# A change to a kernel

A Trainium2 kernel in raw Bass. Each change is traced through the code before it is run; then its result is given, and at the end why.

## The inputs

From the reference program:

~~~python
D_MODEL = 1024
BATCH = 1
SEQ = 1024
DEPTH = 1
MEM_LEN = 256
ROPE_THETA = 10000.0
MAX_POS_OFFSET = 1024
RET_HEADS = 4
RET_DK = 64
RET_DV = 64
RET_CHUNK = 128
RET_W = RET_HEADS * RET_DV
SGU_GROUPS = 4
SGU_DIM = 64
SGU_CHUNK = 128
SGU_W = SGU_GROUPS * SGU_DIM
MLA_HEADS = 8
MLA_Q_RANK = 256
MLA_KV_RANK = 128
MLA_NOPE = 64
MLA_ROPE = 32
MLA_V = 64
MLA_W = MLA_HEADS * MLA_V
ATTN_BLOCK = 128
D_MIX = RET_W + SGU_W + MLA_W
IN_COLS = 4 * RET_W + 2 * SGU_W + MLA_Q_RANK + MLA_KV_RANK + MLA_ROPE
XA_HEADS = 4
XA_DIM = 128
XA_W = XA_HEADS * XA_DIM
N_EXPERTS = 16
N_GROUPS = 4
EXPERTS_PER_GROUP = N_EXPERTS // N_GROUPS
TOP_K = 2
D_EXPERT = 256
DEEPNORM_ALPHA = (2 * DEPTH) ** 0.25
DEEPNORM_BETA = (8 * DEPTH) ** -0.25
LN_EPS = 1e-5
kernel_name = 'hybrid_retention_sgu_mla_moe'
~~~

The reference program's inputs, by name, type and shape:

~~~text
x: float32 [1, 1024, 1024]
mem: float32 [1, 256, 1024]
positions: int32 [1, 1024]
w_in: float32 [1, 1024, 1952]
w_out: float32 [1, 1024, 1024]
sgu_ln_g: float32 [1, 256]
sgu_ln_b: float32 [1, 256]
sgu_w: float32 [1, 4, 128, 128]
sgu_b: float32 [1, 4, 128]
mla_q_norm_g: float32 [1, 256]
mla_w_uq: float32 [1, 256, 768]
mla_kv_norm_g: float32 [1, 128]
mla_w_ukv: float32 [1, 128, 1024]
xa_wq: float32 [1, 1024, 512]
xa_wk: float32 [1, 1024, 512]
xa_wv: float32 [1, 1024, 512]
xa_wo: float32 [1, 512, 1024]
ln_mix_g: float32 [1, 1024]
ln_mix_b: float32 [1, 1024]
ln_xa_g: float32 [1, 1024]
ln_xa_b: float32 [1, 1024]
ln_moe_g: float32 [1, 1024]
ln_moe_b: float32 [1, 1024]
router_w: float32 [1024, 16]
router_bias: float32 [16]
expert_w_gate: float32 [1, 16, 1024, 256]
expert_w_up: float32 [1, 16, 1024, 256]
expert_w_down: float32 [1, 16, 256, 1024]
~~~

## The kernel

This version passes the check below. Parts that the changes do not touch are left out, as marked.

~~~python
import math
import concourse.bass as bass
import numpy as np
from concourse import mybir
f32 = mybir.dt.float32
f32r = mybir.dt.float32r
i32 = mybir.dt.int32
bf16 = mybir.dt.bfloat16
ACT = mybir.ActivationFunctionType
ALU = mybir.AluOpType
AX = mybir.AxisListType
P = 128
S, D = 1024, 1024
NT = S // P
KD = D // P
MEM = 256
RH, RD = 4, 64
# ... lines 18 to 26 left out
NE, NG, EG, DE = 16, 4, 4, 256
# ... lines 28 to 33 stand in the diff
MLA_SCALE = MQ ** -0.5
# ... lines 35 to 40 left out
C_ID, C_MASK, C_DEC, C_QDEC, C_INNER, C_ST, C_FREQ, C_TRI = 0, 128, 256, 768, 1024, 1280, 1282, 1346
# ... lines 42 to 44 left out
def constants():
# ... lines 46 to 50 left out
    for h in range(RH):
# ... lines 52 to 55 left out
        rows = slice(RD * (h % 2), RD * (h % 2) + RD)
# ... lines 57 to 66 left out
    def at(name, kib, shape, dt=f32):
        return nc.alloc_sbuf_tensor_at(name, shape, dt, offset=SBUF_BASE + int(kib * 1024))
    return at
def over(ap, shape):
    return ap.broadcast_to(shape)
def project(nc, k):
    at, A = k.at, k.dram
# ... lines 74 to 88 left out
    mv = at("mv", 205.625, [P, 2])
    rs = at("rs", 205.75, [P, 2])
    halfs = at("halfs", 205.875, [P, 2])
    junk = at("junk", 205.9375, [P, 256])
# ... lines 93 to 112 left out
    with nc.psum_tensor("unit_ps", [P, 4, 512], f32) as ps, \
# ... lines 114 to 219 left out
            def link(ins):
                chain[0] += 1
                ins.then_inc(dve_chain, 1)
                dve.wait_ge(dve_chain, chain[0])
# ... lines 224 to 310 left out
            def link(ins):
                chain[0] += 1
                ins.then_inc(pool_chain, 1)
                pool.wait_ge(pool_chain, chain[0])
# ... lines 315 to 327 left out
def prepare(nc, k):
    at, A, cst = k.at, k.dram, k.cst
# ... lines 330 to 344 left out
    on = at("ret_on", 99, [P, RH, RD])
    ident = cst[:, C_ID:C_ID + P]
# ... lines 347 to 374 left out
    with nc.psum_tensor("banks2", [P, 8, 512], f32) as ps, \
# ... lines 376 to 480 left out
        def _(dve):
            chain = [0]
            def link(ins):
                chain[0] += 1
                ins.then_inc(dve_chain, 1)
                dve.wait_ge(dve_chain, chain[0])
            dve.memset(state[:], 0.0).then_inc(state_zeroed, 1)
            for t in range(NT):
# ... lines 489 to 525 left out
                for h in range(RH):
                    r = slice(RD * (h % 2), RD * (h % 2) + RD)
                    blk = ps[r, 6, (h // 2) * P + RD * (h % 2):(h // 2) * P + RD * (h % 2) + RD]
                    st = state[r, h // 2, r]
# ... lines 530 to 542 left out
            def link(ins):
                chain[0] += 1
                ins.then_inc(pool_chain, 1)
                pool.wait_ge(pool_chain, chain[0])
# ... lines 547 to 557 left out
def attend(nc, k):
    at, A, cst = k.at, k.dram, k.cst
    prob = at("prob", 12, [P, 2, 2, 4 * P])
    probT = at("prob_T", 20, [P, 2, 2, 4 * P])
# ... lines 562 to 569 stand in the diff
    max_ready = k.sem("max_ready")
# ... lines 571 to 576 left out
    dve_chain, zeroed = k.sem("chain3"), k.sem("zeroed")
    with nc.psum_tensor("s_ps", [P, 2, 2, 512], f32) as sps, \
            nc.psum_tensor("t_ps", [P, 2, 512], f32) as tps, \
            nc.psum_tensor("o_ps", [P, 2, 512], f32) as ops, \
            nc.Block() as block:
        @block.sync
# ... lines 583 to 593 stand in the diff
        @block.tensor
# ... lines 595 to 654 left out
        def _(dve):
            chain = [0]
            def link(ins):
                chain[0] += 1
                ins.then_inc(dve_chain, 1)
                dve.wait_ge(dve_chain, chain[0])
# ... lines 661 to 666 left out
            for u in range(len(units) + 1):
# ... lines 668 to 679 left out
                if u >= 1:
# ... lines 681 to 685 left out
                    dve.tensor_copy(probT[:, v % 2, 0, 0:(z - a) * P], tps[:, 0, 0:(z - a) * P]).then_inc(pT_copied, 1)
                    if units[v][0] and v == units.index((units[v][0], 0)) + 1:
                        take(units[v][0] - 1)
            take(NT - 1)
# ... lines 690 to 696 stand in the diff
    mlo = at("mixT_lo", 20, [P, 2, KD, P], f32r)
    wraw = k.w_out_raw
    whi = at("wo_hi", 105, [P, KD, D], f32r)
    wlo = at("wo_lo", 137, [P, KD, D], f32r)
    g = at("ln1_g", 62, [P, D])
    b = at("ln1_b", 66, [P, D])
    st = at("ln1_st", 201.5, [P, 2, 6])
    mv = at("ln1_mv", 201.625, [P, 2, 2])
    rs = at("ln1_rs", 201.75, [P, 2])
    half = at("ln1_half", 201.875, [P, 1])
    ident = cst[:, C_ID:C_ID + P]
    x1 = k.x1
    tmp = at("ln1_tmp", 202, [P, D])
# ... lines 710 to 713 left out
    loaded = k.sem("x_gains_loaded")
    w_hi, w_lo = k.sem("wo_hi_done"), k.sem("wo_lo_done")
    mix_t, m_hi, m_lo = k.sem("mix_t"), k.sem("mix_hi"), k.sem("mix_lo")
    summed, taken = k.sem("mix_summed"), k.sem("mix_taken")
    var_ready, rstd_ready = k.sem("ln1_var"), k.sem("ln1_rstd")
    dve_chain, pool_chain = k.sem("chain4"), k.sem("pool_chain4")
    with nc.psum_tensor("mixT_ps", [P, 2, 2, 512], f32) as tps, \
            nc.psum_tensor("mix_acc", [P, 2, 2, 512], f32) as acc, \
            nc.Block() as block:
# ... lines 723 to 729 stand in the diff
# ... lines 730 to 737 left out
        def _(pe):
# ... lines 739 to 747 left out
            for t in range(NT):
# ... lines 749 to 753 left out
                for s in range(KD):
                    if t == 0:
                        pe.wait_ge(w_lo, s + 1)
                    hi, lo = mhi[:, t % 2, s, :], mlo[:, t % 2, s, :]
# ... lines 758 to 787 left out
        def _(dve):
            chain = [0]
            def link(ins):
                chain[0] += 1
                ins.then_inc(dve_chain, 1)
                dve.wait_ge(dve_chain, chain[0])
            def rest(t):
                dve.wait_ge(m_hi, t + 1)
                dve.tensor_tensor(mlo[:, t % 2].rearrange("p s c -> p (s c)"), tps[:, t % 2].rearrange("p j c -> p (j c)"),
# ... lines 797 to 804 stand in the diff
                dve.tensor_tensor(wlo[:, s, :], wraw[:, s, :], whi[:, s, :].bitcast(f32), ALU.subtract).then_inc(w_lo, 1)
            dve.wait_ge(loaded, 160)
            for t in range(NT):
# ... lines 808 to 814 stand in the diff
                    last = dve.bn_stats(st[:, j, :], x1[:, t, 512 * j:512 * j + 512])
                link(last)
                dve.bn_aggr(mv[:, t % 2, :], st[:].rearrange("p j c -> p (j c)")).then_inc(var_ready, 1)
# ... lines 818 to 829 left out
            def link(ins):
                chain[0] += 1
                ins.then_inc(pool_chain, 1)
                pool.wait_ge(pool_chain, chain[0])
# ... lines 834 to 838 left out
def cross_attend(nc, k):
    at, A, cst = k.at, k.dram, k.cst
# ... lines 841 to 851 left out
    rw = at("router_w", 70, [P, KD, NE])
    tmp = at("ln2_tmp", 81, [P, D])
    rawo = at("xwo_raw", 89, [P, XH, D])
    v_sum, v_taken = k.sem("xv_sum"), k.sem("xv_taken")
    o_loaded, w_hi, w_lo = k.sem("xwo_loaded"), k.sem("xwo_hi_done"), k.sem("xwo_lo_done")
    rw_loaded, x2_t, x2_copied, logit = (k.sem(n) for n in ("rw_loaded", "x2_t", "x2_copied", "logit"))
    st = at("ln2_st", 201.5, [P, 2, 6])
    mv = at("ln2_mv", 201.625, [P, 2, 2])
    rs = at("ln2_rs", 201.75, [P, 2])
    half = at("ln2_half", 201.875, [P, 1])
    nmx = at("xneg_max", 202, [P, XH])
    rsum = at("xrow_sum", 202.0625, [P, XH])
    rinv = at("xrow_inv", 202.125, [P, XH])
    rb = at("router_bias", 24, [P, NE])
# ... lines 866 to 873 left out
    gate = at("gate", 27.75, [P, NT, NE])
    fits = at("fits", 28.25, [P, NT, NE])
    val = at("slot_val", 28.75, [P, NT, NE])
    beats = at("beats", 50, [P, EG, NT * NG, EG])
    gbeats = at("group_beats", 52, [P, NG, NT, NG])
    gsum = at("group_sum", 52.5, [P, NT, NG])
    best = at("best_group", 52.625, [P, NT, NG])
    sel_b = at("selected_b", 52.75, [P, NT, NE], bf16)
    over_cap = at("over_cap", 53, [P, NT, NE])
    den = at("gate_den", 53.5, [P, NT])
# ... lines 884 to 895 stand in the diff
    loaded = k.sem("gains6_loaded")
# ... lines 897 to 901 left out
    summed, taken = k.sem("xsummed"), k.sem("xtaken")
    var_ready, rstd_ready = k.sem("ln2_var"), k.sem("ln2_rstd")
    x2_made = k.sem("x2_made")
    dve_chain, pool_chain = k.sem("chain6"), k.sem("pool_chain6")
    flat = "p j c -> p (j c)"
    BATCHES = [(0, 4), (4, 6), (6, 8)]
    with nc.psum_tensor("x_tps", [P, 2, 512], f32) as tps, nc.psum_tensor("x_qps", [P, 512], f32) as qps, \
            nc.psum_tensor("x_sps", [P, 2, 512], f32) as sps, nc.psum_tensor("x_ops", [P, 512], f32) as ops, \
            nc.psum_tensor("x_acc", [P, 2, 512], f32) as acc, nc.Block(no_gpsimd_drain=True) as block:
# ... lines 911 to 1111 left out
        def _(dve):
            chain = [0]
            def link(ins):
                chain[0] += 1
                ins.then_inc(dve_chain, 1)
                dve.wait_ge(dve_chain, chain[0])
            def x_rest(t):
                dve.wait_ge(x_hi, t + 1)
                dve.tensor_tensor(xlo[:].rearrange(flat), tps[:].rearrange(flat), xhi[:].rearrange(flat).bitcast(f32), ALU.subtract)\
# ... lines 1121 to 1127 stand in the diff
                link(last)
                dve.bn_aggr(mv[:, t % 2, :], st[:].rearrange(flat)).then_inc(var_ready, 1)
            def norm(t):
# ... lines 1131 to 1138 stand in the diff
                for j in range(4):
                    if j < 3:
                        last = dve.tensor_tensor(b[:, j, :, j + 1:4], over(v[:, :, j:j + 1], [P, n, 3 - j]), v[:, :, j + 1:4], ALU.is_ge)
                    if j:
                        last = dve.tensor_tensor(b[:, j, :, 0:j], over(v[:, :, j:j + 1], [P, n, j]), v[:, :, 0:j], ALU.is_gt)
                link(last)
                link(dve.tensor_reduce(out, b.rearrange("p j n i -> p n i j"), AX.X, ALU.add))
            def rank_experts(n):
                lo, hi = BATCHES[n]
# ... lines 1148 to 1159 left out
            def choose(n):
                lo, hi = BATCHES[n]
# ... lines 1162 to 1164 left out
                link(dve.tensor_tensor(sel[:, t, :].rearrange("p t (g e) -> p (t g) e", e=EG), rank[:, t].rearrange("p t g e -> p (t g) e"),
                                       over(best[:, t, :].rearrange("p t g -> p (t g)")[:, :, None], [P, NG * (hi - lo), EG]), ALU.mult))
                dve.tensor_copy(sel_b[:, t, :], sel[:, t, :]).then_inc(chosen, 1)
                link(dve.tensor_tensor(gate[:, t, :], sel[:, t, :], score[:, t, :], ALU.mult))
# ... lines 1169 to 1176 stand in the diff
                dve.wait_ge(placed, n + 1)
                at_row = sps[:, n % 2, 0:NE * (hi - lo)].rearrange("p (t e) -> p t e", e=NE)
                dve.scalar_tensor_tensor(fits[:, t, :], at_row, float(CAP) + 0.5, sel[:, t, :], ALU.is_lt, ALU.mult)
                link(dve.tensor_tensor(val[:, t, :], at_row, over(base[:].rearrange("p g e -> p (g e)")[:, None, :], [P, hi - lo, NE]), ALU.add))
                link(dve.tensor_tensor(val[:, t, :], val[:, t, :], fits[:, t, :], ALU.mult))
                dve.tensor_reduce(code[:, t, 0], val[:, t, :], AX.X, ALU.max)
# ... lines 1183 to 1201 stand in the diff
            x_rest(0)
            take_values(0)
            for t in range(NT + 1):
# ... lines 1205 to 1223 left out
                if t == 0:
# ... lines 1225 to 1227 left out
                    for s in range(XH):
                        dve.wait_ge(w_hi, s + 1)
                        dve.tensor_tensor(k.xwo_lo[:, s, :], rawo[:, s, :], k.xwo_hi[:, s, :].bitcast(f32), ALU.subtract).then_inc(w_lo, 1)
# ... lines 1231 to 1235 left out
                    rank_experts(0)
# ... lines 1237 to 1255 stand in the diff
        def _(pool):
            chain = [0]
            def link(ins):
# ... lines 1259 to 1299 stand in the diff
    hh = at("h", 143, [P, 2, CAP])
# ... lines 1301 to 1307 stand in the diff
    nmean = at("z_neg_mean", 149.59375, [P, 2])
    sq = at("z_squares", 149.625, [P, 2])
    rs = at("z_rstd", 149.65625, [P, 2])
# ... lines 1311 to 1320 stand in the diff
    ysum, z_made, z_stored, held, held_sp = (k.sem(x) for x in ("y_sum", "z_made", "z_stored", "held", "held_sp"))
# ... lines 1322 to 1326 left out
    BANK = [0, 1, 2, 0]
# ... lines 1328 to 1333 left out
    with nc.psum_tensor("rowsT_ps", [P, 3, 512], f32) as tps, nc.psum_tensor("h_ps", [P, 2, 512], f32) as hps, \
            nc.psum_tensor("y_ps", [P, 3, 512], f32) as yps, nc.Block(no_gpsimd_drain=True) as block:
        @block.sync
        def _(sp):
            k.any_over["sp"] = sp.value_load(k.over_flag[0:1, 0:1], min_val=0, max_val=2 * S)
            def hold(sem, value):
                sp.wait_ge(sem, value)
# ... lines 1341 to 1355 stand in the diff
                    sp.dma_start(dn_raw[:], A["w_dn"][bass.ds(n(1, 1), 1)].rearrange("a s p n -> p (a s) n")).then_inc(dn_loaded, 16)
                if not isinstance(e, int):
                    hold(gsum, n(2, 2))
                    sp.dma_start(gate_up[:, b], A["w_gu"][bass.ds(n(1, 2), 1)].rearrange("a s p n -> p (a s) n")).then_inc(gu_loaded[b], 16)
                hold(z_stored, n(32, 128))
                for c in range(2):
                    hold(z_made, n(4, 2 * c + 6))
                    sp.dma_start(k.z_dram[bass.ds(n(CAP, c * P), ROWS[c]), :], z[c][:]).then_inc(z_stored, 16)
# ... lines 1364 to 1367 left out
        def _(pool):
            k.any_over["pool"] = pool.value_load(k.over_flag[0:1, 0:1], min_val=0, max_val=2 * S)
# ... lines 1370 to 1412 stand in the diff
                hold(var_made, n(1, 1))
                hold(out_made, n(2, 2))
                pool.tensor_tensor(rs[:], sq[:], half[:], ALU.pow).then_inc(rstd_made, 1)
                for c in range(2):
                    hold(out_made, n(2, c + 3))
                    pool.indirect_dma_start(A["out"], bass.IndirectOffsetOnAxis(ap=ids[0:ROWS[c], b, c, 1:2], axis=0), o[c][:], None,
                                            bounds_check=S - 1, oob_is_err=False).then_inc(out_scattered, 16)
# ... lines 1420 to 1422 left out
            pool.wait_ge(z_stored, 32 * NE + 128)
        @block.tensor
        def _(pe):
            k.any_over["pe"] = pe.value_load(k.over_flag[0:1, 0:1], min_val=0, max_val=2 * S)
# ... lines 1427 to 1435 stand in the diff
                pe.wait_ge(x_done, n(1, 1))
# ... lines 1437 to 1446 left out
                def down(u, f):
                    c, j = UNITS[u]
                    w = 2 * f + j
                    hi, lo = (t[:, f, c * P:c * P + ROWS[c]] for t in (hhi, hlo))
# ... lines 1451 to 1467 left out
        def _(act):
            k.any_over["act"] = act.value_load(k.over_flag[0:1, 0:1], min_val=0, max_val=2 * S)
            def rows_over():
                for j in range(2):
                    act.activation(xT[:, 4 * j:4 * j + 4, 0:P], tps[:, j, :].rearrange("p (s c) -> p s c", c=P), ACT.Copy)
                act.activation(xT[:, :, P:CAP], tps[:, 2, 0:KD * B1].rearrange("p (s c) -> p s c", c=B1), ACT.Copy).then_inc(x_done, 1)
            def split_down(b):
# ... lines 1475 to 1480 stand in the diff
            rows_over()
            def step(n, h, e, b, last):
                for m in range(2):
                    act.wait_ge(gsum, n(2, m + 1))
                    act.wait_ge(hmul, n(2, m + 1))
                    act.activation(act_g[:, m, :], hps[:, m, 0:CAP], ACT.Silu).then_inc(silu, 1)
# ... lines 1487 to 1496 left out
                for c in range(2):
                    act.wait_ge(mean_made, n(2, c + 1))
                    act.wait_ge(rstd_made, n(1, 1))
                    act.activation(junk[0:ROWS[c], :], z[c][:], ACT.Square, bias=nmean[0:ROWS[c], c:c + 1], accum_out=sq[0:ROWS[c], c:c + 1]).then_inc(squared, 1)
# ... lines 1501 to 1503 left out
        def _(dve):
            k.any_over["dve"] = dve.value_load(k.over_flag[0:1, 0:1], min_val=0, max_val=2 * S)
            def split_down(b, n):
                for s in range(4):
                    dve.wait_ge(dn_hi_done, n(4, s + 1))
                    dve.tensor_tensor(dn_lo[:, b, s, :], dn_raw[:, s, :], dn_hi[:, b, s, :].bitcast(f32), ALU.subtract).then_inc(dn_lo_done, 1)
            def put_out(n):
                dve.wait_ge(rstd_made, n(1, 1))
                dve.wait_ge(out_free, n(1, 1))
# ... lines 1513 to 1523 stand in the diff
                    dve.tensor_tensor(hh[:, m, :], act_g[:, m, :], hps[:, m, CAP:2 * CAP], ALU.mult).then_inc(hmul, 1)
                    dve.wait_ge(hhi_done, n(2, m + 1))
                    dve.tensor_tensor(hlo[:, m, :], hh[:, m, :], hhi[:, m, :].bitcast(f32), ALU.subtract).then_inc(hlo_done, 1)
                put_out(n)
                dve.wait_ge(weight_read, n(1, 1))
                dve.wait_ge(low_gathered[b], h(32, 32))
                dve.wait_ge(z_stored, n(32, 128))
# ... lines 1531 to 1537 stand in the diff
                    dve.wait_ge(z_made, n(4, 2 * c + 6))
                    dve.scalar_tensor_tensor(nmean[r, c:c + 1], zsum[r, c, 0:1], zsum[r, c, 1:2], share[r, :], ALU.add, ALU.mult).then_inc(mean_made, 1)
                for c in range(2):
                    r = slice(0, ROWS[c])
                    dve.wait_ge(mean_made, n(2, c + 1))
                    dve.wait_ge(out_made, n(2, c + 1))
                    dve.scalar_tensor_tensor(tmp[c][:], z[c][:], nmean[r, c:c + 1], g[r, :], ALU.add, ALU.mult).then_inc(centred, 1)
                if not last:
                    split_down(1 - b, lambda a, c: n(a, a + c))
                dve.wait_ge(centred, n(2, 2))
            steps(dve, step)
            put_out(lambda a, c: NE * a + c)
def overflow(nc, k):
    at, A, cst = k.at, k.dram, k.cst
# ... lines 1552 to 1555 left out
    gate = at("ov_gate", 72, [P, 2, P])
    hid = at("ov_hidden", 73, [P, 2, P])
    wgt = at("ov_weight", 74, [P, 1])
    ysb = at("ov_y", 76, [P, D])
    ident = cst[:, C_ID:C_ID + P]
    x2 = k.x1
# ... lines 1562 to 1567 left out
    tmp = at("ov_ln_tmp", 88, [P, D])
    st, mv, rs, half = at("ov_st", 92, [P, 2, 6]), at("ov_mv", 92.125, [P, 2]), at("ov_rs", 92.25, [P, 1]), at("ov_half", 92.375, [P, 1])
    gathered, gains, half_made = k.sem("ov_gathered"), k.sem("ov_gains"), k.sem("ov_half_made")
    chain, var_made, out_made, stored = k.sem("ov_chain"), k.sem("ov_var_made"), k.sem("ov_out_made"), k.sem("ov_stored")
# ... lines 1572 to 1578 left out
    with nc.psum_tensor("ovT_ps", [P, 2, 512], f32) as tps, nc.psum_tensor("ov_h_ps", [P, 512], f32) as hps, \
            nc.psum_tensor("ov_y_ps", [P, 2, 512], f32) as yps, nc.Block(no_gpsimd_drain=True) as block:
        @block.sync
        def _(sp):
            with sp.If(k.any_over["sp"] > 0):
                def expert(e):
                    sp.wait_ge(w_used, e + 1)
                    sp.dma_start(gu[:], A["w_gu"][bass.ds(e, 1)].rearrange("a s p n -> p (a s) n")).then_inc(w_loaded, 16)
                    sp.dma_start(dn[:], A["w_dn"][bass.ds(e, 1)].rearrange("a s p n -> p (a s) n")).then_inc(w_loaded, 16)
                sp.dma_start(g[:], over(A["ln_moe_g"], [P, D])).then_inc(gains, 16)
                sp.dma_start(b_[:], over(A["ln_moe_b"], [P, D])).then_inc(gains, 16)
                sp.sem_inc(w_used, 1)
# ... lines 1591 to 1597 stand in the diff
            with pool.If(k.any_over["pool"] > 0):
# ... lines 1599 to 1605 stand in the diff
                    pool.wait_ge(var_made, t + 1)
                    pool.tensor_tensor(rs[:], mv[:, 1:2], half[:], ALU.pow).then_inc(rstd_made, 1)
# ... lines 1608 to 1646 left out
        def _(dve):
            with dve.If(k.any_over["dve"] > 0):
# ... lines 1649 to 1653 left out
                def tile(n, e, t):
                    dve.wait_ge(y_out, n + 1)
                    dve.tensor_copy(xs[:], xT[:, bass.ds(t, 1)].rearrange("p t s c -> p (t s) c")).then_inc(staged, 1)
                    dve.tensor_copy(wgt[:], k.comb_over[:, bass.ds(t, 1), bass.ds(e, 1)].rearrange("p t e -> p (t e)")).then_inc(weighted, 1)
                    dve.wait_ge(silu, n + 1)
# ... lines 1659 to 1665 stand in the diff
                over_all(dve, lambda e: None, tile)
# ... lines 1667 to 1673 stand in the diff
                    dve.wait_ge(chain, 4 * t + 1)
                    dve.bn_aggr(mv[:], st[:].rearrange("p j c -> p (j c)")).then_inc(chain, 1)
                    dve.wait_ge(chain, 4 * t + 2)
                    dve.tensor_scalar(mv[:, 1:2], mv[:, 1:2], EPS / ALPHA ** 2, None, ALU.add).then_inc(var_made, 1)
                    dve.scalar_tensor_tensor(tmp[:], x, mv[:, 0:1], g[:], ALU.subtract, ALU.mult).then_inc(chain, 1)
# ... lines 1679 to 1683 left out
def program(nc, A, upto=99):
    k = Shared()
    k.dram = A
    k.at = at = placer(nc)
    k.sem = nc.alloc_semaphore
# ... lines 1689 to 1706 left out
    k.wukv = at("w_ukv", 198, [P, 2 * MW])
# ... lines 1708 to 1733 stand in the diff
        def sem(name):
            used.append(nc.alloc_semaphore(name))
            return used[-1]
        k.sem = sem
# ... lines 1738 to 1781 left out
~~~

## The check

Each version is built for the chip and then run in the instruction-level simulator with its race detector on. The run must end, and the outputs must be finite and agree with the reference within bounds. A version can fail by a data race, a semaphore race, a deadlock, NaN or inf, wrong values, a read of memory that it has not written, or a refusal by the build. The simulator fills memory that was never written with NaN and refuses most reads of bytes that still belong to an earlier tile. The race detector takes semaphore waits and drains, with what follows from them, as order. Queue order serves between TensorE's matmuls and transposes, except in the row-tile case below; on another engine it does not order a compute instruction's write after an earlier compute instruction's read, whatever the distance. It also counts as data races, when nothing orders them, two engines on one PSUM bank and 32-partition quadrant, reads included; two matmuls from different row tiles of one tiling mode into one bank and quadrant; and two Pool instructions in which different Q7 cores both read or both write the same 16 partitions, the cores being counted from each operand's start partition. A wait on an engine's compute instruction covers its earlier compute instructions. Most reads of SBUF or PSUM bytes last written under another tensor's name are refused, padding included.

## Change 1, to the kernel above

~~~diff
--- before.py
+++ after.py
@@ -28,6 +28,8 @@
 CAP = 176
 SLOTS = NE * CAP
 NOWHERE = 65535
+ROW = D + NE + 4
+R_HIGH, R_LOW = D + NE, D + NE + 1
 RUN = [g * EG + e for e in range(EG) for g in range(NG)]
 EPS = 1e-5
 ALPHA = 2.0 ** 0.25
@@ -562,8 +564,7 @@
     nmx = at("neg_max", 28, [P, 2, 2])
     rsum = at("row_sum", 28.0625, [P, NT, MH])
     rinv = at("row_inv", 28.5, [P, NT, MH])
-    zeros = at("zeros", 185, [P, D])
-    no_info = at("no_info", 189, [P, (SLOTS // P) * 4])
+    zeros = at("zeros", 185, [P, ROW])
     ident = cst[:, C_ID:C_ID + P]
     units = [(i, h) for i in range(NT) for h in range(0, MH, 2 if i < 4 else 1)]
     scored = k.sem("scored")
@@ -583,11 +584,10 @@
         def _(sp):
             for s in range(KD):
                 sp.dma_start(k.w_out_raw[:, s, :], A["w_out"][s * P:(s + 1) * P, :]).then_inc(k.w_out_loaded, 16)
-            sp.wait_ge(zeroed, 2)
+            sp.wait_ge(zeroed, 1)
             for t in range(SLOTS // P):
                 sp.dma_start(k.xs_dram[t * P:(t + 1) * P, :], zeros[:]).then_inc(k.rows_zeroed, 16)
-                sp.dma_start(k.z_dram[t * P:(t + 1) * P, :], zeros[:]).then_inc(k.rows_zeroed, 16)
-            sp.dma_start(k.info_dram.rearrange("(p r) c -> p (r c)", p=P), no_info[:]).then_inc(k.rows_zeroed, 16)
+                sp.dma_start(k.z_dram[t * P:(t + 1) * P, :], zeros[:, 0:D]).then_inc(k.rows_zeroed, 16)
         def parts(u):
             i, h = units[u]
             return [(h, 0, i + 1), (h + 1, 0, i + 1)] if i < 4 else [(h, 0, 4), (h, 4, i + 1)]
@@ -690,7 +690,6 @@
         @block.gpsimd
         def _(pool):
             pool.memset(zeros[:], 0.0).then_inc(zeroed, 1)
-            pool.memset(no_info[:].bitcast(i32), NOWHERE).then_inc(zeroed, 1)
 def mix_out(nc, k):
     at, A, cst = k.at, k.dram, k.cst
     mhi = at("mixT_hi", 12, [P, 2, KD, P], f32r)
@@ -723,7 +722,7 @@
         @block.sync
         def _(sp):
             for t in range(NT):
-                sp.dma_start(x1[:, t, :], A["x"][t * P:(t + 1) * P, :]).then_inc(loaded, 16)
+                sp.dma_start(x1[:, t, 0:D], A["x"][t * P:(t + 1) * P, :]).then_inc(loaded, 16)
             sp.dma_start(g[:], over(A["ln_mix_g"], [P, D])).then_inc(loaded, 16)
             sp.dma_start(b[:], over(A["ln_mix_b"], [P, D])).then_inc(loaded, 16)
             sp.wait_ge(w_lo, KD)
@@ -797,8 +796,8 @@
                                   mhi[:, t % 2].rearrange("p s c -> p (s c)").bitcast(f32), ALU.subtract).then_inc(m_lo, 1)
             def norm(t):
                 dve.wait_ge(rstd_ready, t + 1)
-                link(dve.scalar_tensor_tensor(tmp[:], x1[:, t, :], mv[:, t % 2, 0:1], g[:], ALU.subtract, ALU.mult))
-                link(dve.scalar_tensor_tensor(x1[:, t, :], tmp[:], rs[:, t % 2:t % 2 + 1], b[:], ALU.mult, ALU.add))
+                link(dve.scalar_tensor_tensor(tmp[:], x1[:, t, 0:D], mv[:, t % 2, 0:1], g[:], ALU.subtract, ALU.mult))
+                link(dve.scalar_tensor_tensor(x1[:, t, 0:D], tmp[:], rs[:, t % 2:t % 2 + 1], b[:], ALU.mult, ALU.add))
             rest(0)
             for s in range(KD):
                 dve.wait_ge(w_hi, s + 1)
@@ -808,7 +807,7 @@
                 if t + 1 < NT:
                     rest(t + 1)
                 dve.wait_ge(summed, t + 1)
-                dve.scalar_tensor_tensor(x1[:, t, :], x1[:, t, :], ALPHA, acc[:, t % 2].rearrange("p j c -> p (j c)"), ALU.mult, ALU.add)\
+                dve.scalar_tensor_tensor(x1[:, t, 0:D], x1[:, t, 0:D], ALPHA, acc[:, t % 2].rearrange("p j c -> p (j c)"), ALU.mult, ALU.add)\
                    .then_inc(taken, 1)
                 dve.wait_ge(taken, t + 1)
                 for j in range(2):
@@ -884,12 +883,8 @@
     code = at("slot_code", 53.5625, [P, NT, 2])
     none = at("no_slot", 53.625, [P, NT, 2])
     base = at("expert_base", 29.25, [P, NG, EG])
-    comb = at("combine", 29.375, [P, NT, NE])
-    of_slot = at("of_slot", 54, [P, NT, 2, NE])
     ovsum = at("over_sum", 53.9375, [P, 1], bf16)
     neg_done, chosen, placed, slots_made = k.sem("neg_exp_done"), k.sem("chosen"), k.sem("placed"), k.sem("slots_made")
-    info_made = k.info_made
-    info_i = k.info[:].bitcast(i32)
     weights_made, ov_made, ov_sum, consts_made = k.sem("weights_made"), k.sem("over_made"), k.sem("over_summed"), k.sem("consts6")
     ident = cst[:, C_ID:C_ID + P]
     x1 = k.x1
@@ -1121,7 +1116,7 @@
                    .then_inc(x_lo, 1)
             def residual(t):
                 dve.wait_ge(summed, t + 1)
-                dve.scalar_tensor_tensor(x1[:, t, :], x1[:, t, :], ALPHA, acc[:].rearrange(flat), ALU.mult, ALU.add).then_inc(taken, 1)
+                dve.scalar_tensor_tensor(x1[:, t, 0:D], x1[:, t, 0:D], ALPHA, acc[:].rearrange(flat), ALU.mult, ALU.add).then_inc(taken, 1)
                 dve.wait_ge(taken, t + 1)
                 for j in range(2):
                     last = dve.bn_stats(st[:, j, :], x1[:, t, 512 * j:512 * j + 512])
@@ -1131,8 +1126,8 @@
                 if t == 0:
                     dve.wait_ge(loaded, 48)
                 dve.wait_ge(rstd_ready, t + 1)
-                link(dve.scalar_tensor_tensor(tmp[:], x1[:, t, :], mv[:, t % 2, 0:1], g[:], ALU.subtract, ALU.mult))
-                dve.scalar_tensor_tensor(x1[:, t, :], tmp[:], rs[:, t % 2:t % 2 + 1], b[:], ALU.mult, ALU.add).then_inc(x2_made, 1)
+                link(dve.scalar_tensor_tensor(tmp[:], x1[:, t, 0:D], mv[:, t % 2, 0:1], g[:], ALU.subtract, ALU.mult))
+                dve.scalar_tensor_tensor(x1[:, t, 0:D], tmp[:], rs[:, t % 2:t % 2 + 1], b[:], ALU.mult, ALU.add).then_inc(x2_made, 1)
                 dve.wait_ge(x2_made, t + 1)
             def rank_of(out, b, v):
                 n = v.shape[1]
@@ -1169,8 +1164,8 @@
                 link(dve.tensor_reduce(den[:, t], gate[:, t, :], AX.X, ALU.add))
                 link(dve.tensor_scalar(den[:, t], den[:, t], ALPHA, None, ALU.mult))
                 link(dve.reciprocal(den[:, t], den[:, t]))
-                dve.tensor_tensor(comb[:, t, :], gate[:, t, :], over(den[:, t][:, :, None], [P, hi - lo, NE]), ALU.mult)\
-                   .then_inc(weights_made, 1)
+                dve.tensor_tensor(x1[:, t, D:D + NE].rearrange("p t (e g) -> p t g e", g=NG), gate[:, t, :].rearrange("p t (g e) -> p t g e", e=EG),
+                                  over(den[:, t][:, :, None, None], [P, hi - lo, NG, EG]), ALU.mult).then_inc(weights_made, 1)
             def number(n):
                 lo, hi = BATCHES[n]
                 t = slice(lo, hi)
@@ -1183,19 +1178,9 @@
                 link(dve.tensor_reduce(code[:, t, 1], val[:, t, :], AX.X, ALU.add))
                 link(dve.tensor_tensor(code[:, t, 1], code[:, t, 1], code[:, t, 0], ALU.subtract))
                 link(dve.tensor_scalar(none[:, t, :], code[:, t, :], 0.5, float(NOWHERE + 1), ALU.is_lt, ALU.mult))
-                dve.scalar_tensor_tensor(k.slot[:, t, :], code[:, t, :], -1.0, none[:, t, :], ALU.add, ALU.add).then_inc(slots_made, 1)
-            def describe(n):
-                lo, hi = BATCHES[n]
-                t = slice(lo, hi)
-                dve.wait_ge(slots_made, n + 1)
-                dve.wait_ge(weights_made, n + 1)
-                if n == 0:
-                    dve.wait_ge(consts_made, 5)
-                shape = [P, hi - lo, 2, NE]
-                link(dve.tensor_tensor(of_slot[:, t], over(val[:, t, None, :], shape), over(code[:, t, :, None], shape), ALU.is_equal))
-                link(dve.tensor_tensor(of_slot[:, t], of_slot[:, t], over(comb[:, t, None, :], shape), ALU.mult))
-                dve.tensor_reduce(k.info[:, t, :, 0], of_slot[:, t], AX.X, ALU.add).then_inc(info_made, 1)
-                dve.tensor_copy(info_i[:, t, 0, 1], k.slot[:, t, 1]).then_inc(info_made, 1)
+                link(dve.scalar_tensor_tensor(k.slot[:, t, :], code[:, t, :], -1.0, none[:, t, :], ALU.add, ALU.add))
+                dve.tensor_copy(x1[:, t, R_HIGH], k.slot[:, t, 0])
+                dve.tensor_scalar(x1[:, t, R_LOW], k.slot[:, t, 1], float(-NOWHERE), None, ALU.add).then_inc(slots_made, 1)
             def take_values(m):
                 dve.wait_ge(v_sum, m + 1)
                 dve.tensor_copy(k.xv[:, m, :], acc[:, m, :]).then_inc(v_taken, 1)
@@ -1237,19 +1222,17 @@
             norm(NT - 1)
             rank_experts(1)
             choose(1)
+            number(1)
             rank_experts(2)
-            number(1)
             choose(2)
             number(2)
-            for n in range(3):
-                describe(n)
             dve.wait_ge(slots_made, 3)
             link(dve.tensor_tensor(over_cap[:], sel[:], fits[:], ALU.subtract))
             link(dve.tensor_reduce(den[:, 0:1], over_cap[:], AX.XY, ALU.add))
             dve.tensor_copy(ovsum[:], den[:, 0:1]).then_inc(ov_made, 1)
             dve.wait_ge(weights_made, 3)
             dve.tensor_tensor(k.comb_over[:].rearrange("p t (e g) -> p t g e", g=NG), over_cap[:].rearrange("p t (g e) -> p t g e", e=EG),
-                              comb[:].rearrange("p t (g e) -> p t g e", e=EG), ALU.mult)
+                              x1[:, :, D:D + NE].rearrange("p t (e g) -> p t g e", g=NG), ALU.mult)
             dve.wait_ge(ov_sum, 1)
             link(dve.tensor_copy(k.over_flag[:], ops[0:1, 0:1]))
         @block.gpsimd
@@ -1259,41 +1242,44 @@
                 chain[0] += 1
                 ins.then_inc(pool_chain, 1)
                 pool.wait_ge(pool_chain, chain[0])
-            def scatter(n):
+            def scatter(n, tiles):
                 pool.wait_ge(slots_made, n + 1)
-                if n == 0:
-                    pool.wait_ge(k.rows_zeroed, 16 * (2 * (SLOTS // P) + 1))
-                for t in range(*BATCHES[n]):
+                pool.wait_ge(weights_made, n + 1)
+                if tiles[0] == 0:
+                    pool.wait_ge(consts_made, 5)
+                    pool.wait_ge(k.rows_zeroed, 16 * 2 * (SLOTS // P))
+                for t in tiles:
                     pool.wait_ge(x2_made, t + 1)
                     for j in range(2):
                         pool.indirect_dma_start(k.xs_dram, bass.IndirectOffsetOnAxis(ap=k.slot[:, t, j:j + 1], axis=0), x1[:, t, :], None,
-                                                bounds_check=SLOTS - 1, oob_is_err=False)\
-                            .then_inc(k.rows_scattered, 16)
+                                                bounds_check=SLOTS - 1, oob_is_err=False).then_inc(k.rows_scattered, 16)
             imprecise = dict(allow_small_or_imprecise_dtypes=True)
             pool.memset(ones[:], 1.0).then_inc(consts_made, 1)
             pool.tensor_copy(tri[:], cst[:, C_TRI:C_TRI + P]).then_inc(consts_made, 1)
             pool.iota(base[:], [[CAP, NG], [NG * CAP, EG]], base=0, channel_multiplier=0, **imprecise).then_inc(consts_made, 1)
-            pool.memset(info_i, NOWHERE).then_inc(consts_made, 1)
-            pool.wait_ge(consts_made, 4)
-            pool.iota(info_i[:, :, 0, 2], [[P, NT]], base=0, channel_multiplier=1).then_inc(consts_made, 1)
+            pool.iota(x1[:, :, R_LOW + 1], [[P, NT]], base=-NOWHERE, channel_multiplier=1, **imprecise).then_inc(consts_made, 1)
+            pool.memset(x1[:, :, R_LOW + 2:ROW], 0.0).then_inc(consts_made, 1)
             link(pool.memset(half[:], -0.5))
             for t in range(NT):
+                if t == NT - 1:
+                    scatter(0, [0])
                 pool.wait_ge(var_ready, t + 1)
                 link(pool.tensor_scalar(mv[:, t % 2, 1:2], mv[:, t % 2, 1:2], EPS, None, ALU.add))
                 pool.tensor_tensor(rs[:, t % 2:t % 2 + 1], mv[:, t % 2, 1:2], half[:], ALU.pow).then_inc(rstd_ready, 1)
-            for n in range(3):
-                scatter(n)
+            scatter(0, [1, 2, 3])
+            scatter(1, [4, 5])
+            scatter(2, [6, 7])
 def experts(nc, k):
     at, A, cst = k.at, k.dram, k.cst
     B1 = CAP - P
     ROWS = (P, B1)
     dn_hi = at("e_dn_hi", 12, [P, 2, 4, 512], f32r)
     dn_lo = at("e_dn_lo", 28, [P, 2, 4, 512], f32r)
-    rows = [[at(f"x_rows{b}{c}", 44 + 8 * c + 4 * b, [ROWS[c], D]) for c in range(2)] for b in range(2)]
-    z = [at(f"z{c}", 60 + 4 * c, [ROWS[c], D]) for c in range(2)]
-    tmp = [at(f"ln3_tmp{c}", 68 + 4 * c, [ROWS[c], D]) for c in range(2)]
-    o = [at(f"ln3_out{c}", 76 + 4 * c, [ROWS[c], D]) for c in range(2)]
-    junk = at("ln3_junk", 84, [P, D])
+    rows = [at(f"x_rows{b}", 44 + 8.25 * b, [P, 2, ROW]) for b in range(2)]
+    z = [at(f"z{c}", 60.5 + 4 * c, [ROWS[c], D]) for c in range(2)]
+    tmp = [at(f"ln3_tmp{c}", 68.5 + 4 * c, [ROWS[c], D]) for c in range(2)]
+    o = [at(f"ln3_out{c}", 76.5 + 4 * c, [ROWS[c], D]) for c in range(2)]
+    junk = at("ln3_junk", 84.5, [P, D])
     g, b_ = k.g3, k.b3
     gate_up, dn_raw = k.e_gu, k.e_dn
     xT = at("xgT", 137, [P, KD, CAP])
@@ -1301,7 +1287,9 @@
     act_g = at("silu_g", 144.5, [P, 2, CAP])
     hhi = at("h_hi", 146, [P, 2, CAP], f32r)
     hlo = at("h_lo", 147.5, [P, 2, CAP], f32r)
-    info = at("slot_info", 149, [P, NE, 2, 4])
+    slot_id = at("slot_number", 149, [P, NE, 2])
+    is_high = at("slot_is_high", 149.25, [P, 2])
+    where = at("slot_where", 149.28125, [P, 2, 2])
     wgt = at("slot_weight", 149.5, [P, 2, 2])
     ids = at("slot_ids", 149.53125, [P, 2, 2, 2], i32)
     zsum = at("z_sums", 149.5625, [P, 2, 2])
@@ -1311,10 +1299,11 @@
     half = at("minus_half", 149.6875, [P, 2])
     share = at("minus_share", 149.71875, [P, 1])
     ident = cst[:, C_ID:C_ID + P]
-    info_i = info[:].bitcast(i32)
     gu_loaded, dn_loaded = k.gu_loaded, k.dn_loaded
     rows_loaded = [k.sem("rows_loaded_even"), k.sem("rows_loaded_odd")]
-    info_loaded, consts_made, weight_read, ids_read = k.sem("info_loaded"), k.sem("consts7"), k.sem("weight_read"), k.sem("ids_read")
+    consts_made, weight_read, ids_read = k.sem("consts7"), k.sem("weight_read"), k.sem("ids_read")
+    stats_cleared = k.sem("stats_cleared")
+    fields_cleared, high_known, placed_at = k.sem("fields_cleared"), k.sem("high_known"), k.sem("placed_at")
     rows_t, x_done = k.sem("rows_t"), k.sem("xT_done")
     dn_hi_done, dn_lo_done = k.sem("dn_hi_done"), k.sem("dn_lo_done")
     gsum, silu, hmul, hhi_done, hlo_done = k.sem("gu_sum"), k.sem("silu_done"), k.sem("h_mul"), k.sem("hhi_done"), k.sem("hlo_done")
@@ -1341,15 +1330,11 @@
                 sp.sem_inc(held_sp, 1)
             def fetch(row, b):
                 for c in range(2):
-                    sp.dma_start(rows[b][c][:], k.xs_dram[bass.ds(row + c * P, ROWS[c]), :]).then_inc(rows_loaded[b], 16)
+                    sp.dma_start(rows[b][0:ROWS[c], c, :], k.xs_dram[bass.ds(row + c * P, ROWS[c]), :]).then_inc(rows_loaded[b], 16)
             sp.wait_ge(k.rows_scattered, 16 * 2 * NT)
+            sp.wait_ge(fields_cleared, 2)
             for e in range(2):
                 fetch(e * CAP, e)
-            sp.wait_ge(k.info_scattered, 16 * 2 * NT)
-            sp.wait_ge(consts_made, 1)
-            slots = k.info_dram.rearrange("(n c) w -> c n w", c=CAP)
-            for c in range(2):
-                sp.dma_start(info[0:ROWS[c], :, c, :], slots[c * P:c * P + ROWS[c]]).then_inc(info_loaded, 16)
             def step(n, h, e, b, last):
                 if not last:
                     hold(dn_lo_done, n(4, 4))
@@ -1370,43 +1355,34 @@
             def hold(sem, value):
                 pool.wait_ge(sem, value)
                 pool.sem_inc(held, 1)
-            pool.memset(info_i, NOWHERE).then_inc(consts_made, 1)
-            pool.wait_ge(k.info_made, 6)
-            for t in range(NT):
-                for j in range(2):
-                    pool.indirect_dma_start(k.info_dram, bass.IndirectOffsetOnAxis(ap=k.slot[:, t, j:j + 1], axis=0), k.info[:, t, j, :], None,
-                                            bounds_check=SLOTS - 1, oob_is_err=False).then_inc(k.info_scattered, 16)
             pool.sem_inc(z_stored, 128)
             pool.sem_inc(out_free, 2)
             pool.sem_inc(rstd_made, 1)
-            pool.wait_ge(consts_made, 1)
-            pool.memset(sq[:], float(D)).then_inc(consts_made, 1)
-            pool.memset(zsum[:], 0.0).then_inc(consts_made, 1)
+            imprecise = dict(allow_small_or_imprecise_dtypes=True)
+            pool.iota(slot_id[:], [[CAP, NE], [P, 2]], base=0, channel_multiplier=1, **imprecise).then_inc(consts_made, 1)
             pool.memset(half[:], -0.5).then_inc(consts_made, 1)
-            pool.memset(share[:], -1.0 / D).then_inc(consts_made, 1)
-            pool.memset(rs[:], 1.0).then_inc(consts_made, 1)
-            for c in range(2):
-                pool.memset(tmp[c][:], 0.0).then_inc(consts_made, 1)
-            pool.wait_ge(consts_made, 8)
-            pool.wait_ge(info_loaded, 32)
-            def read_info(e, b):
-                pool.tensor_copy(wgt[:, b, :], info[:, bass.ds(e, 1), :, 0].rearrange("p a c -> p (a c)")).then_inc(weight_read, 1)
-                pool.tensor_copy(ids[:, b], info_i[:, bass.ds(e, 1), :, 1:3].rearrange("p a c w -> p (a c) w")).then_inc(ids_read, 1)
+            pool.wait_ge(consts_made, 2)
+            def read_fields(e, col, n, b):
+                pool.tensor_copy(wgt[:, b, :], rows[b][:, :, bass.ds(col, 1)].rearrange("p c w -> p (c w)")).then_inc(weight_read, 1)
+                pool.tensor_tensor(is_high[:], rows[b][:, :, R_HIGH], slot_id[:, bass.ds(e, 1), :].rearrange("p a c -> p (a c)"), ALU.is_equal).then_inc(high_known, 1)
+                hold(high_known, n)
+                pool.tensor_tensor(where[:], rows[b][:, :, R_LOW:R_LOW + 2], over(is_high[:, :, None], [P, 2, 2]), ALU.mult).then_inc(placed_at, 1)
+                hold(placed_at, n)
+                pool.tensor_scalar(ids[:, b], where[:], float(NOWHERE), None, ALU.add).then_inc(ids_read, 1)
+                hold(ids_read, n)
             def gather_low(b):
                 for c in range(2):
-                    pool.indirect_dma_start(rows[b][c][:], None, k.z_dram, bass.IndirectOffsetOnAxis(ap=ids[0:ROWS[c], b, c, 0:1], axis=0),
+                    pool.indirect_dma_start(rows[b][0:ROWS[c], c, 0:D], None, k.z_dram, bass.IndirectOffsetOnAxis(ap=ids[0:ROWS[c], b, c, 0:1], axis=0),
                                             bounds_check=SLOTS - 1, oob_is_err=False).then_inc(low_gathered[b], 16)
-            read_info(0, 0)
             pool.wait_ge(rows_t, 1)
-            pool.wait_ge(ids_read, 1)
+            read_fields(0, D, 1, 0)
             gather_low(0)
             def step(n, h, e, b, last):
                 if not last:
                     hold(z_made, n(4, 4))
-                    read_info(n(1, 1), 1 - b)
-                    hold(ids_read, n(1, 2))
+                    hold(rows_t, n(1, 2))
+                    read_fields(n(1, 1), n(1, D + 1), n(1, 2), 1 - b)
                     hold(z_stored, n(32, 64))
-                    hold(rows_t, n(1, 2))
                     gather_low(1 - b)
                 hold(squared, n(2, 2))
                 pool.tensor_scalar(sq[:], sq[:], 1.0 / D, EPS / ALPHA ** 2, ALU.mult, ALU.add).then_inc(var_made, 1)
@@ -1427,9 +1403,9 @@
             def turn(b, n):
                 pe.wait_ge(rows_loaded[b], n)
                 for s in range(KD):
-                    pe.transpose(tps[:, s // 4, (s % 4) * P:(s % 4 + 1) * P], rows[b][0][:, s * P:(s + 1) * P], ident)
+                    pe.transpose(tps[:, s // 4, (s % 4) * P:(s % 4 + 1) * P], rows[b][:, 0, s * P:(s + 1) * P], ident)
                 for s in range(KD):
-                    last = pe.transpose(tps[:, 2, s * B1:(s + 1) * B1], rows[b][1][:, s * P:(s + 1) * P], ident[0:B1, 0:B1])
+                    last = pe.transpose(tps[:, 2, s * B1:(s + 1) * B1], rows[b][0:B1, 1, s * P:(s + 1) * P], ident[0:B1, 0:B1])
                 last.then_inc(rows_t, 1)
             turn(0, 32)
             def step(n, h, e, b, last):
@@ -1475,6 +1451,7 @@
                 for s in range(4):
                     act.activation(dn_hi[:, b, s, :], dn_raw[:, s, :], ACT.Copy).then_inc(dn_hi_done, 1)
             act.sem_inc(ysum, 8)
+            act.wait_ge(stats_cleared, 6)
             act.wait_ge(dn_loaded, 16)
             split_down(0)
             act.wait_ge(rows_t, 1)
@@ -1513,11 +1490,19 @@
                 for c in range(2):
                     r = slice(0, ROWS[c])
                     dve.scalar_tensor_tensor(o[c][:], tmp[c][:], rs[r, c:c + 1], b_[r, :], ALU.mult, ALU.add).then_inc(out_made, 1)
+            for b in range(2):
+                dve.memset(rows[b][:, 1, D:ROW], 0.0).then_inc(fields_cleared, 1)
             dve.sem_inc(hmul, 2)
             dve.sem_inc(z_made, 4)
             split_down(0, lambda a, c: c)
             dve.wait_ge(k.gains_loaded, 32)
-            dve.wait_ge(consts_made, 8)
+            dve.memset(sq[:], float(D)).then_inc(stats_cleared, 1)
+            dve.memset(zsum[:], 0.0).then_inc(stats_cleared, 1)
+            dve.memset(share[:], -1.0 / D).then_inc(stats_cleared, 1)
+            dve.memset(rs[:], 1.0).then_inc(stats_cleared, 1)
+            for c in range(2):
+                dve.memset(tmp[c][:], 0.0).then_inc(stats_cleared, 1)
+            dve.wait_ge(stats_cleared, 6)
             def step(n, h, e, b, last):
                 for m in range(2):
                     dve.wait_ge(silu, n(2, m + 1))
@@ -1531,7 +1516,7 @@
                 for u, (c, j) in enumerate(UNITS):
                     r, f = slice(0, ROWS[c]), slice(512 * j, 512 * j + 512)
                     dve.wait_ge(ysum, n(4, u + 9))
-                    dve.scalar_tensor_tensor(z[c][:, f], yps[r, BANK[u], :], wgt[r, b, c:c + 1], rows[b][c][:, f], ALU.mult, ALU.add,
+                    dve.scalar_tensor_tensor(z[c][:, f], yps[r, BANK[u], :], wgt[r, b, c:c + 1], rows[b][r, c, f], ALU.mult, ALU.add,
                                              accum_out=zsum[r, c, j:j + 1]).then_inc(z_made, 1)
                 for c in range(2):
                     r = slice(0, ROWS[c])
@@ -1591,7 +1576,7 @@
                 over_all(sp, expert, None)
                 for t in range(NT):
                     sp.wait_ge(out_made, t + 1)
-                    sp.dma_start(A["out"][t * P:(t + 1) * P, :], x2[:, t, :]).then_inc(stored, 16)
+                    sp.dma_start(A["out"][t * P:(t + 1) * P, :], x2[:, t, 0:D]).then_inc(stored, 16)
                 sp.wait_ge(stored, 16 * NT)
         @block.gpsimd
         def _(pool):
@@ -1599,7 +1584,7 @@
                 pool.memset(half[:], -0.5).then_inc(half_made, 1)
                 pool.wait_ge(turned, NT)
                 for t in range(NT):
-                    pool.indirect_dma_start(x2[:, t, :], None, k.z_dram, bass.IndirectOffsetOnAxis(ap=k.slot[:, t, 0:1], axis=0),
+                    pool.indirect_dma_start(x2[:, t, 0:D], None, k.z_dram, bass.IndirectOffsetOnAxis(ap=k.slot[:, t, 0:1], axis=0),
                                             bounds_check=SLOTS - 1, oob_is_err=False).then_inc(gathered, 16)
                 pool.wait_ge(half_made, 1)
                 for t in range(NT):
@@ -1659,7 +1644,7 @@
                     dve.tensor_tensor(hid[:].rearrange("p f c -> p (f c)"), gate[:].rearrange("p f c -> p (f c)"), hps[:, 2 * P:4 * P], ALU.mult)\
                        .then_inc(h_made, 1)
                     dve.wait_ge(y_out, n + 2)
-                    x = x2[:, bass.ds(t, 1), :].rearrange("p t c -> p (t c)")
+                    x = x2[:, bass.ds(t, 1), 0:D].rearrange("p t c -> p (t c)")
                     dve.tensor_tensor(x, x, ysb[:], ALU.add).then_inc(added, 1)
                 dve.sem_inc(added, 1)
                 dve.sem_inc(y_out, 1)
@@ -1667,7 +1652,7 @@
                 dve.wait_ge(added, NE * NT + 1)
                 dve.wait_ge(gains, 32)
                 for t in range(NT):
-                    x = x2[:, t, :]
+                    x = x2[:, t, 0:D]
                     for j in range(2):
                         last = dve.bn_stats(st[:, j, :], x2[:, t, 512 * j:512 * j + 512])
                     last.then_inc(chain, 1)
@@ -1708,26 +1693,24 @@
     k.wsg = at("sgu_wT", 202, [P, SG, P])
     k.gq, k.gkv, k.sgb = at("q_norm_g", 10, [P, 2]), at("kv_norm_g", 10.0625, [P, 1]), at("sgu_bias", 10.125, [P, SG])
     k.up_loaded, k.up_ready = k.sem("up_loaded"), k.sem("up_ready")
-    k.x1 = at("x1", 169, [P, NT, D])
+    k.x1 = at("x1", 169, [P, NT, ROW])
     k.wk, k.wv, k.kv_loaded = at("xa_wk_raw", 30, [P, KD, XW]), at("xa_wv_raw", 46, [P, KD, XW]), k.sem("kv_loaded")
     k.wq_hi, k.wq_lo = at("wq_hi", 105, [P, KD, XW], f32r), at("wq_lo", 121, [P, KD, XW], f32r)
     k.xwo_hi, k.xwo_lo = at("xwo_hi", 137, [P, XH, D], f32r), at("xwo_lo", 153, [P, XH, D], f32r)
     k.memT = at("memT", 73, [P, KD, MEM])
     k.xkT, k.xv = at("xkT", 12, [P, XH, MEM]), at("xv", 16, [P, 2, XW])
-    k.xs_dram = nc.dram_tensor("slot_rows", [SLOTS, D], f32).ap()
-    k.info_dram = nc.dram_tensor("slot_info", [SLOTS, 4], f32).ap()
+    k.xs_dram = nc.dram_tensor("slot_rows", [SLOTS, ROW], f32).ap()
     k.z_dram = nc.dram_tensor("slot_sums", [SLOTS, D], f32).ap()
-    k.rows_scattered, k.rows_zeroed, k.info_scattered = k.sem("rows_scattered"), k.sem("rows_zeroed"), k.sem("info_scattered")
+    k.rows_scattered, k.rows_zeroed = k.sem("rows_scattered"), k.sem("rows_zeroed")
     k.slot = at("slots", 11, [P, NT, 2], i32)
     k.any_over = {}
     k.over_flag = at("over_flag", 11.0625, [1, 1], i32)
     k.comb_over = at("combine_over", 11.125, [P, NT, NE])
-    k.info = at("token_info", 11.625, [P, NT, 2, 4])
     k.e_gu = at("e_gate_up", 105, [P, 2, KD, 512])
     k.e_dn = at("e_down_raw", 89, [P, 4, 512])
     k.gu_loaded, k.dn_loaded = [k.sem("gate_up_loaded_even"), k.sem("gate_up_loaded_odd")], k.sem("down_loaded")
     k.g3, k.b3 = at("ln3_g", 97, [P, D]), at("ln3_b", 101, [P, D])
-    k.gains_loaded, k.info_made = k.sem("ln3_gains_loaded"), k.sem("info_made")
+    k.gains_loaded = k.sem("ln3_gains_loaded")
     phases = [project, prepare, attend, mix_out, cross_attend, experts, overflow]
     for i, f in enumerate(phases[:upto]):
         used = []
~~~

### Trace

1. The diff, in order.
- Constants: `ROW = D + NE + 4` = 1044, `R_HIGH` = 1040, `R_LOW` = 1041.
- `attend`: `zeros` grows to `[P, ROW]`; `no_info`, its memset and its DMA go; `zeroed` waits for 1.
- `mix_out`: `x1` is read and written as `x1[:, t, 0:D]`.
- `cross_attend`: `comb`, `of_slot`, `describe` and `info_made` go. Weights and slots are written into `x1[:, t, D:]`. `scatter` takes a tile list and waits on `weights_made` and `consts_made`.
- `experts`: `rows` becomes `[P, 2, ROW]`; z, tmp, o and junk move by 0.5 KiB. `slot_id`, `is_high`, `where`, `read_fields`, `fields_cleared` and `stats_cleared` are new.
- `overflow`: slices `0:D`.
- `program`: `k.x1 = at("x1", 169, [P, NT, ROW])`; `xs_dram` has rows of 1044; the info tensors go.

2. `attend`. `zeros` is 4176 bytes from 185 KiB and ends at about 189.08. The removed `no_info` was 22 * 4 * 4 = 352 bytes at 189, to about 189.34. The growth lies inside bytes that `no_info` used in this phase. The single memset increments `zeroed` to 1, which `sp.wait_ge(zeroed, 1)` needs. It writes all 1044 columns that the DMA to `xs_dram` reads.

3. `rows_zeroed`. SLOTS = 16 * 176 = 2816, so 22 trips of two DMAs give 16 * 44 = 704. `pool.wait_ge(k.rows_zeroed, 16 * 2 * (SLOTS // P))` also asks for 704. The removed third kind of DMA is gone from both sides.

4. `x1` space. Each partition now holds 8 * 1044 * 4 = 33408 bytes, or 32.625 KiB. From 169 KiB it ends at 201.625 KiB; before it ended at 201. Which names live between 201 and 201.625 in the phases where x1 is live? `mix_out` has `st = at("ln1_st", 201.5, [P, 2, 6])` and `mv = at("ln1_mv", 201.625, [P, 2, 2])`. `cross_attend` has `ln2_st` at 201.5 and `ln2_mv` at 201.625. None of these lines is changed. The mv tiles start exactly where x1 ends. The st tiles start 128 bytes inside it.

5. Which elements? 201.5 - 169 = 32.5 KiB = 33280 bytes, which is float 8320 of the partition. Tile 7 starts at 7 * 1044 = 7308, so float 8320 is column 1012 of tile 7. `ln1_st` holds 12 floats and therefore covers `x1[:, 7, 1012:1024]`. These are real data columns, not the new fields. Both placements go through the same `at` with the same `SBUF_BASE`, so the base does not separate them. Would the placement be refused at the build? `prob_T` and `mixT_lo` both stand at 20 KiB through this function, so explicit overlaps are used by this kernel on purpose.

6. `mix_out` by hand. SP loads eight x tiles and two gains: 10 * 16 = 160. DVE executes `dve.wait_ge(loaded, 160)` before its tile loop, so tile 7 has landed under the name `x1`, its columns 1012 to 1023 included.
- t = 0: the residual writes `x1[:, 0, 0:D]`; after the `taken` wait, `dve.bn_stats(st[:, j, :], ...)` runs for j = 0 and 1. It writes six floats each, over columns 1012 to 1017 and 1018 to 1023 of tile 7, now under `ln1_st`. The DMA write is ordered before by `loaded`, so this pair is not a race.
- t = 3: the same 12 floats are written again; `link(last)` waits before `bn_aggr`.
- t = 7: `dve.scalar_tensor_tensor(x1[:, t, 0:D], x1[:, t, 0:D], ALPHA, ...)` reads columns 0 to 1023 of tile 7. The last 12 were last written as `ln1_st` at t = 6. Such a read is refused. Without a refusal, the residual would use statistics in place of x.

7. Could something rewrite those columns as x1 between t = 0 and t = 7? Within this block the printed writers of x1 are the loads, all finished by then, the residual of tile t and `norm`, which names tile t. The residual of tile 7 is the first of these to produce tile 7 again, and it is the reader itself. The lines between t's steps that are left out would have to reload tile 7 to save it; the load loop is printed in full and runs once.

8. Is a race met before that read? Earlier st writes and earlier DVE reads of x1 tiles 0 to 6 share no bytes. At t = 7 itself, `bn_stats` with j = 0 writes columns 1012 to 1017 while j = 1 reads columns 512 to 1023 with no wait between. The Trainium skill's VectorE page says that the DRAIN between DVE ops does not make a same-engine read-after-write safe. That is a true hazard, but it comes after the residual read.

9. `cross_attend` fields. Weights fill columns 1024 to 1039, `R_HIGH` is 1040, `R_LOW` is 1041, the iota writes 1042, the memset 1043. All 1044 columns have a writer before `scatter` reads the row. The two DVE field writes are on one queue and the second carries `slots_made`, so its wait covers the first. `ln2_st` again covers columns 1012 to 1023 of tile 7, the same fault in a later phase.

10. `experts` space. `rows` takes 2 * 1044 * 4 = 8352 bytes against a pitch of 8.25 KiB = 8448; b = 1 ends before 60.5. z ends at 68.5, tmp at 76.5, o at 84.5, junk at 88.5, below `e_dn` at 89. `slot_id` is 128 bytes from 149, `is_high` is at 149.25, `where` ends at about 149.297, below `wgt` at 149.5.

11. `read_fields`. Partitions 48 to 127 of half c = 1 have their fields cleared by the two memsets, and `fetch` waits for `fields_cleared` 2. An unused slot's row holds zeros, so `where` is 0 and the id is 65535, out of bounds and skipped. For the high slot, `R_LOW` holds slot - 65535 and adding 65535 restores it exactly in fp32. No fault here.

12. Weighing. The overlap of `x1` with `ln1_st` is fixed by the offsets and occurs on every schedule. It is met in `mix_out`, before any new field, scatter or gather runs. The forecast is a refused read at tile 7: bytes of `x1` that hold `ln1_st`'s data. The bn_stats hazard and wrong values are what would follow if that read were let through.

Verdict before the run: it reads memory that it has not written, or goes out of bounds (chance of passing: 3 in 100).

### Result

The version was refused by the build.

~~~text
AssertionError: tensor_tensor on nc.gpsimd: is_equal with in0 dt.float32, in1 dt.float32 and out dt.float32 has no Pool-engine datapath: with a floating-point out the Pool engine runs only pow, or add, subtract and mult on floating-point inputs (neuron-cc: NCC_IBIR766 "the Pool engine only supports pow/add/subtract/mult for float TensorTensor", or NCC_IXCG966 / NCC_IXCG083 when in0 is a 32- or 64-bit integer); use nc.vector.tensor_tensor
  line 1721, in program: f(nc, k)
  line 1352, in experts: @block.gpsimd
  line 1378, in _: read_fields(0, D, 1, 0)
  line 1367, in read_fields: pool.tensor_tensor(is_high[:], rows[b][:, :, R_HIGH], slot_id[:, bass.ds(e, 1), :].rearrange("p a c -> p (a c)"), ALU.is_equal).then_inc(high_known, 1)
~~~

## Trying a fix

The message refuses an `is_equal` `tensor_tensor` on `nc.gpsimd` with float32 inputs and output. Change 1's `read_fields` issues it on Pool, for `is_high`; at program line 1378 the first call stops the build. With a floating-point output, Pool's `tensor_tensor` has only pow, add, subtract and mult. The repair must turn row slot number minus `slot_id` into 1.0 or 0.0 on Pool: a `subtract`, a wait, then a comparison with the constant 0.0. VectorE could compare directly, but needs new cross-engine waits around left-out lines. The build stopped before any run, so the overlap of trace steps 4 to 6 remains: `x1` ends at 201.625 KiB, past `ln1_st` and `ln2_st` at 201.5. Both move to 201.6875, between `mv` (ends near 201.641) and `rs` (201.75).

~~~diff
--- before.py
+++ after.py
@@ -700,5 +700,5 @@
     g = at("ln1_g", 62, [P, D])
     b = at("ln1_b", 66, [P, D])
-    st = at("ln1_st", 201.5, [P, 2, 6])
+    st = at("ln1_st", 201.6875, [P, 2, 6])
     mv = at("ln1_mv", 201.625, [P, 2, 2])
     rs = at("ln1_rs", 201.75, [P, 2])
@@ -855,5 +855,5 @@
     o_loaded, w_hi, w_lo = k.sem("xwo_loaded"), k.sem("xwo_hi_done"), k.sem("xwo_lo_done")
     rw_loaded, x2_t, x2_copied, logit = (k.sem(n) for n in ("rw_loaded", "x2_t", "x2_copied", "logit"))
-    st = at("ln2_st", 201.5, [P, 2, 6])
+    st = at("ln2_st", 201.6875, [P, 2, 6])
     mv = at("ln2_mv", 201.625, [P, 2, 2])
     rs = at("ln2_rs", 201.75, [P, 2])
@@ -1305,4 +1305,5 @@
     stats_cleared = k.sem("stats_cleared")
     fields_cleared, high_known, placed_at = k.sem("fields_cleared"), k.sem("high_known"), k.sem("placed_at")
+    apart = k.sem("slot_apart")
     rows_t, x_done = k.sem("rows_t"), k.sem("xT_done")
     dn_hi_done, dn_lo_done = k.sem("dn_hi_done"), k.sem("dn_lo_done")
@@ -1365,5 +1366,7 @@
             def read_fields(e, col, n, b):
                 pool.tensor_copy(wgt[:, b, :], rows[b][:, :, bass.ds(col, 1)].rearrange("p c w -> p (c w)")).then_inc(weight_read, 1)
-                pool.tensor_tensor(is_high[:], rows[b][:, :, R_HIGH], slot_id[:, bass.ds(e, 1), :].rearrange("p a c -> p (a c)"), ALU.is_equal).then_inc(high_known, 1)
+                pool.tensor_tensor(is_high[:], rows[b][:, :, R_HIGH], slot_id[:, bass.ds(e, 1), :].rearrange("p a c -> p (a c)"), ALU.subtract).then_inc(apart, 1)
+                hold(apart, n)
+                pool.tensor_scalar(is_high[:], is_high[:], 0.0, None, ALU.is_equal).then_inc(high_known, 1)
                 hold(high_known, n)
                 pool.tensor_tensor(where[:], rows[b][:, :, R_LOW:R_LOW + 2], over(is_high[:, :, None], [P, 2, 2]), ALU.mult).then_inc(placed_at, 1)
~~~

The subtraction is a permitted Pool operation, and slot numbers below 65536 subtract exactly, so zero means the same slot. `apart` rises once per call and is awaited at `n`, before the in-place comparison. Each 48-byte `st` tile ends near 201.734 KiB, below `rs`. The remaining risks are a refusal of the comparison in Pool's `tensor_scalar`, a tensor in left-out lines near 201 KiB, and faults in the new scatter order. A pass is more likely than not. Chance of passing: 72 in 100.

The patched version deadlocked.

~~~text
DeadlockException: Deadlock detected!
simulate(): machine quiescent with 15 timeline(s) still parked — deadlock:
  Core 0: ACT waits for DVE, DVE waits for ACT.
  The program has branches, so an instruction said to be still to come may never run.
  Core 0: ACT is stuck at I-7910 (EventSemaphore, just before kernel.py:1455): stats_cleared (Sem169) is 0 and must be >= 6. DVE I-8097 (M
~~~

### A second try, on top of the first

The first fault is gone: the build passed and the `experts` code runs, so Pool's comparison was accepted. A deadlock that the refusal hid now shows. ACT stands before kernel.py:1455 with `stats_cleared` at 0, needing 6; the message is cut inside its DVE part. In change 1, ACT waits for `stats_cleared` before `split_down(0)`, the source of `dn_hi_done`. DVE waits for `dn_hi_done` in its own `split_down(0, ...)`, which precedes all six memsets that raise `stats_cleared`. The added ACT wait closes the cycle. A repair must let ACT produce the high parts first and still order the memsets before ACT's printed accumulation into `sq`. Moving that wait behind `split_down(0)` does both; moving DVE's six memsets forward would also serve but touches more lines.

~~~diff
--- before.py
+++ after.py
@@ -1455,7 +1455,7 @@
                     act.activation(dn_hi[:, b, s, :], dn_raw[:, s, :], ACT.Copy).then_inc(dn_hi_done, 1)
             act.sem_inc(ysum, 8)
-            act.wait_ge(stats_cleared, 6)
             act.wait_ge(dn_loaded, 16)
             split_down(0)
+            act.wait_ge(stats_cleared, 6)
             act.wait_ge(rows_t, 1)
             rows_over()
~~~

ACT's `split_down(0)` needs only the loaded weights, and its four `dn_hi_done` increments release DVE. DVE then waits for gains that do not depend on this ACT wait, and makes six memsets, which release ACT before its first step. No count changes. A further fault in `read_fields` or the row transfers may still be hidden, since the first expert step had not begun on ACT. Chance of passing: 77 in 100.

The patched version passed the check.

The run confirms that this build accepts `is_equal` in Pool's `tensor_scalar` and that the start-up deadlock is gone; the patched version was not run on a chip. Together the patches remove the refused compare and the deadlock, as the runs show, and the overlap, by the arithmetic of the offsets. They give up nothing of the change, at the price of one Pool compute instruction and one `hold` per call. The move of the `st` tiles was never tested alone, so its need is not proven.

Two statements need correction. "The repair must turn row slot number minus `slot_id` into 1.0 or 0.0 on Pool" is too strong: a compare on VectorE with waits also serves. "A repair must let ACT produce the high parts first" is false: with DVE's six memsets ahead of its `split_down`, ACT's wait may stay where it was. The statement that the gains do not depend on the ACT wait rested on left-out lines when it was made. The last run bears it out, since DVE's six memsets stand behind the wait for the gains and ACT waits for those memsets.

## Why change 1 failed

The rule that decides the build comes from the message: a compare is outside what a Pool `tensor_tensor` with a floating-point out can run, and `rows`, `slot_id` and `is_high` take the default `dt=f32` of `at`. Before the change the `is_equal` that matched slots stood on `dve`, in `describe`, so the rule was not met.

The run showed a second fault. Two engines deadlock when each waits for increments that the other issues only after its own wait. Before the change Pool made the memsets of `sq`, `zsum` and the rest and raised `consts_made`; DVE waited for it after `split_down`, and the printed start of ACT had no such wait. Pool did not depend on the split, so no cycle could form. The change gave the memsets to DVE, after its `split_down(0, ...)`, which waits for ACT's `dn_hi_done`. It gave ACT a wait for the memsets ahead of the `split_down(0)` that raises `dn_hi_done`.

On a chip. The build refuses this version, so no program exists and nothing reaches a chip.

The trace in hindsight. Step 11 went wrong. It followed the values through `read_fields` and ended "No fault here", without asking whether Pool accepts `ALU.is_equal` in a `tensor_tensor` with a float32 output. The printed Pool `tensor_tensor` lines of the kernel before the change use only `ALU.pow`, while the compares stand on `dve`, a hint to test the operand rule.

Step 12 ranked by run order and put `mix_out` first. The build reached `experts` with `mix_out` already built, so the overlap of steps 4 to 6 did not stop it. Its arithmetic holds, but what the overlap would do was not run: the patched version lacks it, with both st tiles at 201.6875.

No step followed the waits at the start of `experts` on ACT and DVE; step 11 looked only at the two memsets that clear the fields. The first try missed them too, and its run ended in the deadlock there.

To carry over. When a change adds a compare on Pool, check the operation together with the instruction form and the input and output dtypes against what Pool accepts before tracing values. Rank a build refusal ahead of any fault that needs a run. When memsets move to another engine, follow each new wait from both sides.
